# A change to a kernel

A Trainium2 kernel in raw Bass. Each change is traced through the code before it is run; then its result is given, and at the end why.

## The inputs

From the reference program:

~~~python
D_MODEL = 1024
BATCH = 1
SEQ = 512
DEPTH = 2
CHUNK = 64
HGRN_BLOCK = 16
SB_BLOCK = 128
N_EVEN = (DEPTH + 1) // 2
N_ODD = DEPTH // 2
A_HEADS = 4
A_DK = 128
A_DV = 128
A_QK = A_HEADS * A_DK
A_V = A_HEADS * A_DV
B_HEADS = 4
B_HD = 128
B_WIDTH = B_HEADS * B_HD
P_EVEN = 2 * A_QK + 2 * A_V + 3 * B_WIDTH
MIX_EVEN = A_V + B_WIDTH
C_HEADS = 8
C_DQK = 64
C_DV = 128
C_QK = C_HEADS * C_DQK
C_V = C_HEADS * C_DV
C_CONV = 4
P_ODD = 2 * C_QK + 2 * C_V + 2 * C_HEADS
FFN_DIM = 2816
FFN_CONV = 3
EPS = 1e-6
DEPTH_2 = 1
HEAD_DIM = 64
N_HEADS = D_MODEL // HEAD_DIM
N_HEADS_A = N_HEADS // 2
N_HEADS_B = N_HEADS - N_HEADS_A
DILATED_CONFIGS = ((128, 1), (512, 4), (2048, 16))
BLOCK = 128
KV_RANK = D_MODEL // 8
IDX_HEADS = 8
IDX_DIM = 64
IDX_SCALE = (IDX_HEADS * IDX_DIM) ** -0.5
TOPK_MAX = 256
D_FF = -(-8 * D_MODEL // (3 * 256)) * 256
D_IN = sum(SPLITS)
_drawn_inputs = setup_inputs
def setup_inputs(seed=0):
    out = dict(first_inputs(seed))
    for name, value in second_inputs(seed + 1).items():
        if name != "x":
            out[name + "_2"] = value
    return out
def setup_inputs(seed=0):
    import zlib
    import numpy as np
    out = dict(_drawn_inputs(seed))
    spreads = {}
    factors = {'norm_mix_g': 4.187,
     'norm_ffn_g': 4.337,
     'hgrn_norm_g': 7.382,
     'odd_conv_b': 7.48,
     'odd_norm_g': 8.0,
     'ffn_conv_b': 5.152,
     'b_ada_2': 3.361,
     'g_attn_2': 3.771,
     'kv_norm_g_2': 8.0,
     'g_ffn_2': 8.0,
     'g_final_2': 2.791}
    for name, (base, spread) in spreads.items():
        noise = np.random.default_rng([zlib.crc32(name.encode()), seed]).standard_normal(out[name].shape)
        drawn = base * np.exp(spread * noise) if base else spread * noise
        out[name] = jnp.asarray(drawn.astype(out[name].dtype))
    for name, factor in factors.items():
        out[name] = (out[name] * factor).astype(out[name].dtype)
    return out
~~~

## The kernel

This version passes the check below. Parts that the changes do not touch are left out, as marked.

~~~python
from contextlib import ExitStack
import numpy as np
import concourse.bass as bass
from concourse import mybir
F32 = mybir.dt.float32
F32R = mybir.dt.float32r
U8 = mybir.dt.uint8
ALU = mybir.AluOpType
ACT = mybir.ActivationFunctionType
ds = bass.ds
P = 128
D = 1024
T = 512
KT = D // P
NTB = T // P
FF = 2816
FT = FF // P
EPS = 1e-6
CHUNK = 1024
RAW = 2
SPL = 4
TRI = sum(T - P * i for i in range(NTB))
NEG = -1e30
TAKEN = -3e38
TOPK = min(256, T // 4)
# ... lines 26 to 29 left out
COL = {}
NCOL = 0
for _name, _n in COLS:
    COL[_name] = NCOL
    NCOL += _n
# ... lines 35 to 41 stand in the diff
_g = (1, 1, 1, 1)
for _name, _n, _u in PHASES:
    N0[_name], G0[_name] = NCHUNK, _g
    NCHUNK += _n
    _g = tuple(a + b for a, b in zip(_g, _u))
ADA_EARLY = 16
ADA_SLOTS = 4
WARM = (2, 4, 4, 8)
DOWN = (8, 8, 6)
OFF_I = [0, 512, 1024, 896]
OFF_J = [896, 1024, 512, 0]
BANK_I = [(0, 0), (1, 0), (2, 0), (1, 384)]
BANK_J = [(1, 384), (2, 0), (1, 0), (0, 0)]
def slopes():
# ... lines 56 to 66 stand in the diff
NCONST = 0
for _name, _n in CONST:
    CST[_name] = NCONST
    NCONST += _n
NMASK = 11
def constants():
    p = np.arange(128)[:, None]
    f = np.arange(128)[None, :]
    c = np.zeros((128, NCONST), np.float32)
    c[:, CST["ident"]:][:, :128] = (p == f)
    c[:, CST["ones"]:][:, :128] = 1.0
    c[:, CST["neg_incl"]:][:, :128] = -(p >= f).astype(np.float32)
# ... lines 79 to 81 left out
    u = np.arange(512)[None, :]
    dist = p + 384 - u
    c[:, CST["dist"]:][:, :512] = dist
    mult = (dist >= 0) * ((dist <= 128).astype(int) + (dist % 4 == 0) + (dist % 16 == 0))
    c[:, CST["logmult"]:][:, :512] = np.where(mult > 0, np.log(np.maximum(mult, 1)), NEG)
# ... lines 87 to 99 left out
class Link:
# ... lines 101 to 106 left out
    def inside(self, i, per):
        self.base = self.n
        self.n = self.base + i * per
    def left(self, count, per):
        self.n = self.base + count * per
def build(nc, x_in, wstream, adastream, c_in, cols_in, const_in, mask_in, gatew_in, wiw_in, wuk_in, wuv_in, out):
    with ExitStack() as ctx:
        def sem(name):
            return ctx.enter_context(nc.semaphore(name))
        def sb(name, shape, dt=F32, where=ctx):
            return where.enter_context(nc.sbuf_tensor(name, shape, dt))
# ... lines 118 to 121 left out
        ada_raw = sb("ada_raw", [P, ADA_SLOTS, CHUNK])
        cols = sb("cols", [P, NCOL])
        cact = sb("c_act", [P, 2, D])
# ... lines 125 to 133 left out
        rms = sb("rms", [P, 32])
        rst = sb("rstd", [P, 32])
        work = sb("work", [P, 4, T])
        G = [ctx.enter_context(nc.psum_tensor(f"gemm{i}", [P, T], F32)) for i in range(4)]
        M = [ctx.enter_context(nc.psum_tensor(f"mix{i}", [P, T], F32)) for i in range(4)]
        normps = M[2]
        rstdps = M[3]
        def const(name, n=128, rows=P):
            return cst[0:rows, CST[name]:CST[name] + n]
        def col(name, i=0, n=1):
            return cols[:, ds(COL[name] + i, n)]
        with ExitStack() as r:
            Hhi = sb("h_hi", [P, KT, T], F32R, r)
            Hlo = sb("h_lo", [P, KT, T], F32R, r)
# ... lines 148 to 164 left out
        with ExitStack() as r:
            sb("o_over_h", [P, 2 * KT * T], F32, r)
            NUM = ada_raw[:].rearrange("p s (a t) -> p (s a) t", t=T)
            OE = sb("o_e", [P, 2, TRI], F32, r)
            OW = sb("o_w", [P, 2, TRI], F32, r)
# ... lines 170 to 185 left out
                GF = sb("o_gf", [8, T], F32, gates)
            with ExitStack() as gates:
                GMR = sb("o_gm_hilo", [PAIR, T], F32R, gates)
                GIR = sb("o_gi_hilo", [PAIR, T], F32R, gates)
        with ExitStack() as r:
# ... lines 191 to 215 stand in the diff
        mask_loaded = sem("mask_loaded")
        c_loaded = [sem(f"c_loaded{m}") for m in range(2)]
        small_loaded = sem("small_loaded")
        raw_loaded = [sem(f"raw_loaded{i}") for i in range(RAW)]
        ada_first = [sem(f"ada_first{i}") for i in range(KT)]
# ... lines 221 to 226 left out
        pe_done = sem("pe_done")
        gfree = [sem(f"gemm_free{i}") for i in range(4)]
# ... lines 229 to 237 left out
        hhi_ready = sem("h_hi_tiles")
        h_ready = sem("h_tiles")
# ... lines 240 to 247 left out
        def sig(name):
            if name not in S:
                S[name] = sem(name)
            return S[name]
# ... lines 252 to 257 left out
        def _(sp):
            for m in range(2):
                sp.dma_start(X[:, 2 * m:2 * m + 2, :], x_in[:, 2 * m:2 * m + 2, :]).then_inc(x_loaded[m], 16)
            def ada(a, slot):
                sp.wait_ge(ada_used, a - ADA_SLOTS + 1)
                sp.dma_start(ada_raw[:, slot, :], adastream[ds(a, 1)].rearrange("a p n -> p (a n)")).then_inc(ada_loaded[slot], 16)
            def weights(n, slot, wait):
                if wait:
                    sp.wait_ge(w_split, n - RAW + 1)
                sp.dma_start(raw[:, slot, :], wstream[ds(n, 1)].rearrange("a p n -> p (a n)")).then_inc(raw_loaded[slot], 16)
# ... lines 268 to 287 left out
            sp.wait_ge(h_ready, KT * 5)
            ahead(34, 45, 25)
            first = 4 * 45 + 2 * RAW
# ... lines 291 to 320 left out
        def _(pe):
# ... lines 322 to 325 left out
            def tile_chunk(n, s, bank, uses):
                pe.wait_ge(w_split, n + 1)
                pe.wait_ge(gfree[bank], uses)
                for k in range(KT):
                    mm = three(G[bank][:], whi[s][:, k * P:(k + 1) * P], wlo[s][:, k * P:(k + 1) * P],
                               Hhi[:, k, :], Hlo[:, k, :], k == 0, k == KT - 1)
                mm.then_inc(pe_done, 1)
            def token_body(n, s0, uses, between=None):
                for u in range(4):
                    if u and between is not None:
                        between(u)
                    s = (s0 + u) % SPL
                    pe.wait_ge(w_split, n + u + 1)
                    for j in range(NTB):
                        if u == 0:
                            pe.wait_ge(gfree[j], uses[j])
                        for kk in range(2):
                            k = 2 * u + kk
                            a, b = Hhi[:, k, j * P:(j + 1) * P], Hlo[:, k, j * P:(j + 1) * P]
                            wh, wl = whi[s][:, kk * T:(kk + 1) * T], wlo[s][:, kk * T:(kk + 1) * T]
                            pe.matmul(G[j][:], a, wh, start=(k == 0), stop=False)
                            pe.matmul(G[j][:], a, wl, start=False, stop=False)
                            mm = pe.matmul(G[j][:], b, wh, start=False, stop=(k == KT - 1))
                    mm.then_inc(pe_done, 1)
# ... lines 350 to 364 left out
            def tiles(phase, bodies, done=0, wide=2):
                if done == 0 and phase in FILL:
                    first_tiles(phase, FILL[phase], wide)
                    for u in range(wide, 4):
                        tile_chunk(N0[phase] + u, (N0[phase] + u) % SPL, u, G0[phase][u])
                    first = 1
                else:
                    first = 0
                if bodies > first:
                    with pe.Fori(first, bodies) as i:
                        for u in range(4):
                            tile_chunk(4 * i + N0[phase] + 4 * done + u, (N0[phase] + u) % SPL, u, i + G0[phase][u] + done)
# ... lines 377 to 435 left out
            def stick_z(h):
                bk = G if h % 2 == 0 else M
# ... lines 438 to 448 left out
            def stick_r(h):
                bk = G if h % 2 == 0 else M
# ... lines 451 to 460 left out
            def stick_o(h):
                bk = G if h % 2 == 0 else M
# ... lines 463 to 468 left out
            def level(L):
                bk = M
# ... lines 471 to 560 left out
            def mscores(h):
                rows = slice(64 * (h % 2), 64 * (h % 2) + 64)
# ... lines 563 to 643 left out
            def index_logits(h):
                rows = slice(64 * (h % 2), 64 * (h % 2) + 64)
                bk = M if h % 2 else G
                if h == 0:
                    for u in range(4):
                        pe.wait_ge(gfree[u], G0["attn_in"][u])
# ... lines 650 to 652 left out
                if h >= 2:
                    pe.wait_ge(sig("ix_relu"), h - 1)
                for j in range(NTB):
                    b, o = BANK_J[j]
                    mm = pe.matmul(bk[b][:, o:o + P * (j + 1)], T2[rows, h // 2, j * P:(j + 1) * P], T2[rows, 4, 0:P * (j + 1)],
# ... lines 658 to 661 left out
            for j in range(NTB):
                mm = pe.transpose(M[3][:, 8 * j:8 * j + 8], wirow[:, j * P:(j + 1) * P], const("ident")[0:8, 0:8])
            mm.then_inc(sig("wi_t"), 1)
            for h in range(1, 8):
                index_logits(h)
            pe.wait_ge(sig("ckv_sq"), 1)
            pe.wait_ge(sig("ix_relu"), 8)
# ... lines 669 to 754 stand in the diff
            down("down2", 2)
            norm(6)
        @block.vector
        def _(dve):
            link = Link(dve, dve_step)
            diags = [0]
            def product_sum(w, c, start, total):
                dve.tensor_tensor_reduce(w, w, c, 1.0, start, ALU.mult, ALU.add, total).then_inc(ada_used, 1)
            def ada_chunks(q, turn, us, c):
                if us[0] == 0:
                    dve.wait_ge(mod_added, q - 3)
                for u in us:
                    dve.wait_ge(ada_loaded[u], 16 * turn + 16)
                    product_sum(ada_raw[:, u, :], c, 0.0, modsum[:, u:u + 1])
                if us[-1] == 3:
                    dve.wait_ge(ada_used, 4 * q + 4)
                    dve.tensor_tensor(modv[:, ds(4 * q, 4)], modsum[:], cols[:, ds(4 * q + COL["ada_b"], 4)], ALU.add).then_inc(mod_added, 1)
            C1, C2 = cact[:, 0, :], cact[:, 1, :]
            def residual(n, m, bank, gate):
                dve.wait_ge(pe_done, n + 1)
                dve.scalar_tensor_tensor(out=X[:, ds(m, 1), :].rearrange("p a t -> p (a t)"), in0=G[bank][:], scalar=modv[:, ds(gate + m, 1)],
                                         in1=X[:, ds(m, 1), :].rearrange("p a t -> p (a t)"), op0=ALU.mult, op1=ALU.add).then_inc(gfree[bank], 1)
            def add_square(r, m, slot, first):
# ... lines 778 to 794 left out
            def norm(r, fill, g, shift_scale, first_gain=None):
# ... lines 796 to 816 left out
                def low(k):
                    dve.wait_ge(hhi_ready, KT * fill + k + 1)
                    b = shift_scale[0] + k
                    dve.scalar_tensor_tensor(out=Hlo[:, k, :], in0=work[:, k % 4, :], scalar=modv[:, b:b + 1],
                                             in1=Hhi[:, k, :].bitcast(F32), op0=ALU.add, op1=ALU.subtract).then_inc(h_ready, 1)
# ... lines 822 to 827 left out
            for bank in range(4):
                dve.memset(rms[:, bank:bank + 1], 0.0).then_inc(gfree[bank], 1)
# ... lines 830 to 863 left out
            def stick_p(h):
                bk = G if h % 2 == 0 else M
# ... lines 866 to 876 left out
                    ins = dve.tensor_tensor(PP[:, h % 2, o], PP[:, h % 2, o], const("after"), ALU.mult)
# ... lines 878 to 900 left out
            def copies(L):
                bk = M
# ... lines 903 to 931 left out
                    ins = dve.tensor_scalar(work[:, h, j * P:(j + 1) * P], const("ident"), rst[:, 4 * h + j:4 * h + j + 1], None, ALU.mult)
# ... lines 933 to 1085 left out
            def mweight_sum(h):
# ... lines 1087 to 1091 left out
                dve.tensor_tensor(total[:, 3 * P:T], total[:, 3 * P:T], w[:, OFF_I[3]:OFF_I[3] + P], ALU.add).then_inc(sig("mwsum"), 1)
# ... lines 1093 to 1097 left out
            def variances(turn, heads):
                dve.wait_ge(sig("mabs"), turn)
# ... lines 1100 to 1102 left out
                dve.tensor_tensor(GB[:], GB[:], M[2][0:8, :], ALU.add).then_inc(sig("mvar"), 1)
            def inverses(turn, pair):
                dve.wait_ge(sig("mrms"), turn)
                link(dve.reciprocal(GM[:], GA[:]))
                pair_rows(pair, GM[:]).then_inc(sig("minv"), 1)
            def normed_head(h):
                dve.wait_ge(sig("minv_bc"), h + 1)
                dve.wait_ge(sig("my"), h + 1)
                if h >= 4:
                    dve.wait_ge(h_ready, KT * 4 + h - 3)
                dve.tensor_tensor(work[:, h % 4, :], NUM[:, h, :], M[1 + 2 * (h % 2)][:], ALU.mult).then_inc(sig("mixo"), 1)
# ... lines 1114 to 1144 left out
            normed_x(4, col("final_g", 0, 8), bank=M[1], done=True)
            dve.wait_ge(small_loaded, 112)
            dve.tensor_copy(wi_hi[:], wi_f[:]).then_inc(sig("wi_hi"), 1)
            dve.wait_ge(sig("wi_hi"), 1)
            dve.tensor_tensor(wi_lo[:], wi_f[:], wi_hi[:].bitcast(F32), ALU.subtract).then_inc(sig("wi_split"), 1)
            def seg(j, n=None):
                return slice(OFF_J[j], OFF_J[j] + (P * (j + 1) if n is None else n))
            dve.wait_ge(sig("wi_ready"), 1)
            for h in range(8):
                dve.wait_ge(sig("ix_relu"), h + 1)
                if h >= 1:
                    dve.wait_ge(sig("ix_add"), h)
# ... lines 1157 to 1165 stand in the diff
            rms_n[0] += 1
            inverse_rms(4, rms_n[0])
            spread(0)
            for j in range(NTB):
# ... lines 1170 to 1242 stand in the diff
            norm(6, 8, col("g_ffn", 0, 8), (120, 128))
            ffn("ffn2", 2, None)
            down("down2", 6, 136)
            normed_x(7, col("g_final", 0, 8))
        @block.scalar
        def _(act):
# ... lines 1249 to 1251 left out
            def square(m, slot):
                act.activation(sqt[:, slot, :], X[:, ds(m, 1), :].rearrange("p a t -> p (a t)"), ACT.Square).then_inc(sq_ready, 1)
            def norm(r, fill, shift, table=None):
                nrm[0] += 1
                act.wait_ge(norm_sum, nrm[0])
                act.activation(rms[:, 0:4], normps[:, 0:4], ACT.Sqrt, bias=col("eps"), scale=1.0 / D).then_inc(rms_ready, 1)
# ... lines 1258 to 1260 left out
            def high_tiles(shift):
                for k in range(KT):
                    act.wait_ge(t_ready, scaled[0] + k + 1)
                    act.activation(Hhi[:, k, :], work[:, k % 4, :], ACT.Identity, bias=modv[:, shift + k:shift + k + 1]).then_inc(hhi_ready, 1)
                scaled[0] += KT
            act.dma_start(cact[:, 0, :], c_in[:, 0, :]).then_inc(c_loaded[0], 16)
# ... lines 1267 to 1269 left out
            act.dma_start(cols[:], cols_in).then_inc(cols_loaded, 16)
# ... lines 1271 to 1273 left out
            act.dma_start(cact[:, 1, :], c_in[:, 1, :]).then_inc(c_loaded[1], 16)
            act.wait_ge(c_loaded[0], 16)
            act.activation(cact[:, 0, :], cact[:, 0, :], ACT.Silu).then_inc(cact_ready, 1)
# ... lines 1277 to 1286 left out
            act.activation(rms[:, 0:4], normps[:, 0:4], ACT.Sqrt, bias=col("eps"), scale=1.0 / D).then_inc(rms_ready, 1)
            for k in range(KT):
                act.wait_ge(sig("first_gain"), k + 1)
                act.wait_ge(sig("first_scaled"), k + 1)
                if k >= 4:
                    act.wait_ge(h_ready, k - 3)
                link(act.activation(work[:, k % 4, :], XN[:, k, :], ACT.Identity, scale=acol[:, k:k + 1], bias=modv[:, k:k + 1]))
                act.activation(Hhi[:, k, :], work[:, k % 4, :], ACT.Copy).then_inc(hhi_ready, 1)
            act.wait_ge(c_loaded[1], 16)
            act.activation(cact[:, 1, :], cact[:, 1, :], ACT.Silu).then_inc(cact_ready, 1)
            def empty(c, tile, scale=1.0):
                act.wait_ge(pe_done, N0["even_in"] + c + 1)
                act.activation(PT[:, tile, :], G[c % 4][:], ACT.Copy, scale=scale).then_inc(gfree[c % 4], 1)
            for c in range(8):
                empty(c, 8 + c)
            for u in range(4):
                act.wait_ge(gfree[u], G0["even_in"][u] + 2)
# ... lines 1304 to 1306 left out
            act.activation(rms[:, 30:31], cols[:, 0:1], ACT.Copy).then_inc(sig("lvl_qk"), 1)
            act.activation(KP[:], KK[:], ACT.Copy).then_inc(sig("kp_init"), 1)
# ... lines 1309 to 1312 left out
            for u in range(4):
                act.wait_ge(gfree[u], G0["even_in"][u] + 3)
# ... lines 1315 to 1319 left out
            def stick_soft(h):
                bk = G if h % 2 == 0 else M
# ... lines 1322 to 1330 left out
            def stick_weights(h):
                bk = G if h % 2 == 0 else M
# ... lines 1333 to 1373 left out
            def squares(r, phase, gain=None):
                act.preload_act_table(ACT.Sqrt)
                with act.Fori(0, 2) as i:
                    for u in range(4):
# ... lines 1378 to 1380 left out
                        if gain is not None:
                            act.wait_ge(gsq_added, 4 * i + u + 1)
                            act.activation(work[:, u % 2, :], X[:, ds(4 * i + u, 1), :].rearrange("p a t -> p (a t)"), ACT.Square,
                                           scale=cols[:, ds(4 * i + gain + u, 1)]).then_inc(gsq_ready, 1)
            squares(1, "even_out")
            norm(1, 2, 24, ACT.Gelu_apprx_tanh)
            def ffn(phase, f, taps, bias):
                with act.Fori(0, 11) as i:
                    for jj in range(2):
# ... lines 1390 to 1393 left out
                        if taps is not None:
                            act.activation(y, G[2 * jj][:], ACT.Identity, bias=cols[:, ds(j + bias, 1)],
                                           scale=cols[:, ds(j + taps + 2 * FT, 1)]).then_inc(y_ready, 1)
# ... lines 1397 to 1411 left out
            with act.Fori(0, 2) as i:
                for u in range(4):
# ... lines 1414 to 1416 left out
                    act.activation(y, G[u][:], ACT.Identity, bias=cols[:, ds(c + COL["oconv_b"], 1)],
                                   scale=cols[:, ds(c + COL["oconv_w"] + 24, 1)]).then_inc(sig("oy"), 1)
# ... lines 1419 to 1429 left out
            act.activation(GE[:], GE[:], ACT.Ln, bias=1.0).then_inc(sig("gate_soft"), 1)
            act.wait_ge(sig("gate_m"), 1)
            act.activation(GE[:], GE[:], ACT.Exp, scale=-1.0).then_inc(sig("gate_scans"), 1)
            with act.Fori(0, 2) as i:
                act.wait_ge(pe_done, 4 * i + N0["odd_in"] + 12)
                for j in range(4):
                    act.activation(OV[:, j, ds(512 * i, 512)], G[j][:], ACT.Copy).then_inc(gfree[j], 1)
            def decays(h):
                act.wait_ge(sig("mexpo"), h + 1)
                act.activation(OE[:, h % 2, :], OE[:, h % 2, :], ACT.Exp).then_inc(sig("mexp"), 1)
            def numerators(h):
# ... lines 1441 to 1444 left out
                act.activation(NUM[:, h, :], G[3][:], ACT.Copy).then_inc(sig("mnum"), 1)
            def gate_out(c):
                act.wait_ge(pe_done, N0["odd_in"] + 16 + c + 1)
# ... lines 1448 to 1451 left out
            def roots(turn):
                act.wait_ge(sig("mvar"), turn)
                act.activation(GA[:], GB[:], ACT.Sqrt, scale=1.0 / P).then_inc(sig("mrms"), 1)
            def head_high(h):
                act.wait_ge(sig("mixo"), h + 1)
                act.activation(Hhi[:, h, :], work[:, h % 4, :], ACT.Copy).then_inc(hhi_ready, 1)
# ... lines 1458 to 1477 left out
            act.wait_ge(pe_done, N0["idx_in"])
            act.dma_start(wi_f[:], wiw_in).then_inc(small_loaded, 16)
            act.dma_start(DL[:], const_in[:, CST["dist"]:CST["dist"] + 1024]).then_inc(small_loaded, 16)
            act.dma_start(wuk[:], wuk_in).then_inc(small_loaded, 16)
            act.dma_start(wuv[:], wuv_in).then_inc(small_loaded, 16)
            def root():
                nrm[0] += 1
                act.wait_ge(norm_sum, nrm[0])
                act.activation(rms[:, 0:4], normps[:, 0:4], ACT.Sqrt, bias=col("eps"), scale=1.0 / D).then_inc(rms_ready, 1)
            root()
            act.wait_ge(sig("second_mean"), 1)
            act.activation(rms[:, 8:12], rst[:, 4:8], ACT.Sqrt, bias=col("eps"), scale=1.0 / D).then_inc(rms_ready, 1)
            high_tiles(96)
            for c in range(6):
                act.wait_ge(pe_done, N0["idx_in"] + c + 1)
                if c == 5:
                    link(act.activation(sqt[:, 0, :], G[1][:], ACT.Square))
                act.activation(T2[:, c, :], G[c % 4][:], ACT.Copy).then_inc(gfree[c % 4], 1)
            act.activation(rms[:, 30:31], cols[:, 0:1], ACT.Copy).then_inc(sig("ckv_sq"), 1)
            act.wait_ge(sig("wi_mm"), 1)
            act.activation(wirow, M[0][0:8, :], ACT.Copy, scale=IDX_SCALE).then_inc(sig("wi_rows"), 1)
            act.wait_ge(sig("wi_t"), 1)
            act.activation(wi[:], M[3][:, 0:32], ACT.Copy).then_inc(sig("wi_ready"), 1)
            for h in range(8):
                bk = M if h % 2 else G
# ... lines 1503 to 1568 stand in the diff
            squares(6, "down2")
            root()
    return nc
def tile_chunks(w):
    m = w.shape[1] // 128
    return w.reshape(8, 128, m, 128).transpose(2, 1, 0, 3).reshape(m, 128, 1024)
def token_chunks(w):
    g = w.shape[1] // 512
    return w.reshape(4, 2, 128, g, 512).transpose(3, 0, 2, 1, 4).reshape(4 * g, 128, 1024)
def down_chunks(w):
    t = w.reshape(FT, 128, 8, 128).transpose(2, 1, 0, 3)
    out = np.zeros((8, 3, 128, 8, 128), w.dtype)
    out[:, 0], out[:, 1], out[:, 2, :, :6] = t[:, :, 0:8], t[:, :, 8:16], t[:, :, 16:22]
    return out.reshape(24, 128, 1024)
def pair_tiles(w):
    return w.reshape(D, 2, FT, 128).transpose(0, 2, 1, 3).reshape(D, 2 * FF)
def prepare(i):
    w = i["even_w_in"][0]
    qa, fa, ia, ga, qb, kb, vb = [w[:, 512 * n:512 * n + 512] for n in range(7)]
    o = i["odd_w_in"][0]
    b = i["w_in_2"][0]
    b_qa, b_ka, b_va, b_qb = [b[:, 512 * n:512 * n + 512] for n in range(4)]
    ckv, qi, ki, wi = b[:, 2048:2176], b[:, 2176:2688], b[:, 2688:2752], b[:, 2752:2760]
    chunks = [tile_chunks(np.concatenate([qa, fa, ga, qb, kb], 1)), token_chunks(np.concatenate([ia, vb], 1)),
# ... lines 1593 to 1599 stand in the diff
    def ada(a):
        return a.T.reshape(48, 128, 1024)
    adastream = np.concatenate([ada(i["ada_w"][0]), ada(i["ada_w"][1]), ada(i["w_ada_2"][0])], 0)
    adastream[0:16] = adastream[0:16].reshape(2, 8, 128, 1024).transpose(1, 0, 2, 3).reshape(16, 128, 1024)
    crow = np.stack([i["c"].reshape(1024), i["c_2"].reshape(1024)])
    cols = np.zeros((128, NCOL), np.float32)
    def put(name, v):
        v = np.asarray(v, np.float32).reshape(-1, 128).T
        cols[:, COL[name]:COL[name] + v.shape[1]] = v
    put("ada_b", np.concatenate([i["ada_b"].reshape(-1), i["b_ada_2"].reshape(-1)]))
# ... lines 1610 to 1613 left out
    cols[:, COL["eps"]] = EPS
    cols[0:8, COL["gate_b"]] = i["odd_gate_b"][0, 0:8]
    cols[0:8, COL["gate_b"] + 1] = i["odd_gate_b"][0, 8:16]
    c, m = constants()
    def small(w_):
        n = w_.shape[1]
        return np.ascontiguousarray(w_.reshape(8, 128, n).transpose(1, 0, 2).reshape(128, 8 * n))
    gates = np.zeros((D, GW), o.dtype)
    gates[:, 0:8], gates[:, 32:40] = o[:, 3072:3080], o[:, 3080:3088]
    return {
# ... lines 1624 to 1631 stand in the diff
    from concourse.bass_utils import run_bass_kernel_spmd
    nc = bacc.Bacc("TRN2", target_bir_lowering=False, num_devices=1, dynamic_dma_scratch_size=2048)
    arrays = prepare({name: np.asarray(value) for name, value in inputs.items()})
    args = {name: nc.dram_tensor(name, a.shape, mybir.dt.from_np(a.dtype), kind="ExternalInput").ap() for name, a in arrays.items()}
    out = nc.dram_tensor("out", (P, KT, T), F32, kind="ExternalOutput").ap()
    build(nc, out=out, **args)
    result = run_bass_kernel_spmd(nc, [arrays], core_ids=[0]).results[0]["out"]
    return np.ascontiguousarray(result.transpose(1, 0, 2).reshape(D, T).T.reshape(1, T, D))
~~~

## The check

Each version is built for the chip and then run in the instruction-level simulator with its race detector on. The run must end, and the outputs must be finite and agree with the reference within bounds. A version can fail by a data race, a semaphore race, a deadlock, NaN or inf, wrong values, a read of memory that it has not written, or a refusal by the build. The simulator fills memory that was never written with NaN and refuses most reads of bytes that still belong to an earlier tile.

## Change 1, to the kernel above

~~~diff
--- before.py
+++ after.py
@@ -35,7 +35,7 @@
 PHASES = [("even_in", 28, (7, 7, 7, 7)), ("even_out", 8, (2, 2, 2, 2)), ("ffn0", 44, (11, 11, 11, 11)),
           ("down0", 24, (2, 2, 2, 2)), ("odd_in", 24, (4, 4, 4, 4)), ("odd_out", 8, (2, 2, 2, 2)),
           ("ffn1", 44, (11, 11, 11, 11)), ("down1", 24, (2, 2, 2, 2)), ("idx_in", 6, (2, 2, 1, 1)),
-          ("attn_in", 16, (4, 4, 4, 4)), ("attn_out", 8, (2, 2, 2, 2)), ("ffn2", 44, (11, 11, 11, 11)),
+          ("attn_in", 16, (5, 5, 3, 3)), ("attn_out", 8, (2, 2, 2, 2)), ("ffn2", 44, (11, 11, 11, 11)),
           ("down2", 24, (2, 2, 2, 2))]
 N0, G0 = {}, {}
 NCHUNK = 0
@@ -56,11 +56,14 @@
     s = 2.0 ** (-8.0 * (np.arange(N_HEADS, dtype=np.float32) + 1.0) / N_HEADS)
     return [float(v) for v in s[0::2]], [float(v) for v in s[1::2]]
 SLOPE_A, SLOPE_B = slopes()
-QLI = [0, 1, 2, 3, 4, 6, 7, 8]
+PAIR_J = [[(1, 384), (2, 0), (1, 0), (0, 0)], [(4, 384), (2, 256), (4, 0), (3, 0)]]
+SCORE_ORDER = [(0, 3), (1, 3), (0, 1), (1, 2), (0, 2), (1, 1), (0, 0), (1, 0)]
+PIECES = [((0, 0, 0),), ((0, 1, 0), (0, 3, 384)), ((1, 0, 0),), ((1, 1, 0), (1, 3, 384)), ((0, 2, 0), (1, 2, 256))]
 IDX_SCALE = 512.0 ** -0.5
 GW = 40
 PAIR = 40
 EARLY_HEADS = 6
+EARLY_ROUNDS = 6
 CONST = [("ident", 128), ("ones", 128), ("neg_incl", 128), ("neg_ones", 128), ("after", 128),
          ("neg", 128), ("zero", 128), ("dist", 512), ("logmult", 512), ("sel", 1024), ("selcol", 64)]
 CST = {}
@@ -191,25 +194,26 @@
             sb("b_over_h", [P, 2 * KT * T], F32, r)
             T2 = sb("b_t2", [P, 18, T], F32, r)
             VA = sb("b_va", [P, NTB, T], F32, r)
-            CT = sb("b_ct", [P, NTB, P], F32, r)
             SC = sb("b_score", [P, TRI], F32, r)
             DL = sb("b_dist", [P, 1024], F32, r)
-            BI = sb("b_bias", [P, 2, TRI], F32, r)
-            Z = sb("b_z", [P, 2, TRI], F32, r)
-            PS = sb("b_pt", [P, TRI], F32, r)
-            OL = sb("b_ol", [P, T], F32, r)
+            BI = sb("b_bias", [P, 4, TRI], F32, r)
+            zmem = ada_raw[:].rearrange("p s n -> p (s n)")
+            Z = [zmem[:, TRI * i:TRI * i + TRI] for i in range(3)] + [cact[:].rearrange("p m n -> p (m n)")[:, 0:TRI]]
+            PS = sb("b_pt", [P, 2, TRI], F32, r)
+            VB = work
+            SB5 = M + [G[3]]
             wuk = sb("b_wuk", [P, 4, P], F32, r)
-            wuv = sb("b_wuv", [P, 8, 64], F32, r)
-            wi_f = sb("b_wif", [P, 64], F32, r)
+            wuv = sb("b_wuv", [P, T], F32, r)
+            wi_f = BI[:, 0, 0:64]
             wi_hi = sb("b_wihi", [P, 64], F32R, r)
             wi_lo = sb("b_wilo", [P, 64], F32R, r)
             wi = sb("b_wi", [P, 32], F32, r)
-            wirow = OL[0:8, :]
+            wirow = PS[0:8, 0, 0:T]
             top8 = sb("b_top8", [P, 24], F32, r)
-            mx = sb("b_mx", [P, 8], F32, r)
-            nmx = sb("b_nmx", [P, 8], F32, r)
-            rsm = sb("b_rsm", [P, 8], F32, r)
-            sm = sb("b_sm", [P, 8], F32, r)
+            mx = sb("b_mx", [P, 16], F32, r)
+            nmx = sb("b_nmx", [P, 16], F32, r)
+            rsm = sb("b_rsm", [P, 16], F32, r)
+            sm = sb("b_sm", [P, 16], F32, r)
         const_in_sem = sem("const_loaded")
         x_loaded = [sem(f"x_loaded{m}") for m in range(4)]
         cols_loaded = sem("cols_loaded")
@@ -669,86 +673,76 @@
             for j in range(NTB):
                 mm = pe.matmul(normps[:, j:j + 1], sqt[:, 0, j * P:(j + 1) * P], const("ones")[:, 0:1], start=True, stop=True)
             mm.then_inc(norm_sum, 1)
-            tiles("attn_in", 1)
+            def attn_tiles(first):
+                for u in range(4):
+                    tile_chunk(N0["attn_in"] + first + u, (N0["attn_in"] + u) % SPL, u, G0["attn_in"][u] + first // 4)
+            attn_tiles(0)
             bc[0] += 1
             bcast(rstdps, bc[0])
-            tiles("attn_in", 2, done=1)
-            token_body(N0["attn_in"] + 12, N0["attn_in"] + 12, [g + 3 for g in G0["attn_in"]])
+            attn_tiles(4)
             pe.wait_ge(sig("ckv_n"), 1)
+            for u in range(4):
+                pe.matmul(M[u][:], wuk[:, u, :], T2[:, 5, :], start=True, stop=True).then_inc(sig("kb_mm"), 1)
             for j in range(NTB):
-                mm = pe.transpose(M[1][:, j * P:(j + 1) * P], T2[:, 5, j * P:(j + 1) * P], const("ident"))
-            mm.then_inc(sig("ckv_t"), 1)
-            for h in range(8):
-                rows = slice(64 * (h % 2), 64 * (h % 2) + 64)
-                if h == 0:
-                    pe.wait_ge(gfree[0], G0["attn_out"][0])
-                    pe.wait_ge(gfree[1], G0["attn_out"][1])
+                pe.wait_ge(sig("kb_copied"), j + 1)
+                pe.matmul(M[j][:], T2[:, 5, j * P:(j + 1) * P], wuv[:], start=True, stop=True).then_inc(sig("vb_mm"), 1)
+            token_body(N0["attn_in"] + 8, N0["attn_in"] + 8, [g + 2 for g in G0["attn_in"]])
+            def scores(p):
+                if p == 0:
+                    pe.wait_ge(sig("vb_copied"), 4)
+                    pe.wait_ge(gfree[3], G0["attn_out"][3])
+                else:
+                    if p == 4:
+                        pe.wait_ge(gfree[1], G0["attn_out"][1])
+                    pe.wait_ge(sig("att_z"), 2 * p)
+                q0, k0 = (10, 14) if p < 4 else (6, 0)
+                for a, j in SCORE_ORDER:
+                    rows = slice(64 * a, 64 * a + 64)
+                    b, o = PAIR_J[a][j]
+                    mm = pe.matmul(SB5[b][:, o:o + P * (j + 1)], T2[rows, q0 + p % 4, j * P:(j + 1) * P],
+                                   T2[rows, k0 + p % 4, 0:P * (j + 1)], start=True, stop=True)
+                    if j == 0:
+                        mm.then_inc(sig(f"att_s{a}"), 1)
+            def turn(p, pieces):
+                for c in pieces:
+                    n = 5 * p + c
+                    pe.wait_ge(sig("att_p"), 2 * p + (1 if c < 2 else 2))
+                    if n < 2:
+                        pe.wait_ge(gfree[n], G0["attn_out"][n])
+                    else:
+                        pe.wait_ge(sig("att_c"), n - 1)
+                    for a, i, o in PIECES[c]:
+                        z = Z[(2 * p + a) % 4]
+                        for j in range(i, NTB):
+                            mm = pe.transpose(G[n % 2][:, o + P * (j - i):o + P * (j - i) + P],
+                                              z[:, OFF_J[j] + i * P:OFF_J[j] + (i + 1) * P], const("ident"))
+                    mm.then_inc(sig("att_t"), 1)
+            def values(p):
+                if p == 0:
                     pe.wait_ge(gfree[2], G0["attn_out"][2])
-                    pe.wait_ge(gfree[3], G0["attn_out"][3])
-                if h >= 4:
-                    pe.wait_ge(sig("ql_copied"), h - 3)
-                pe.matmul(G[h % 4][:], wuk[rows, h // 2, :], T2[rows, 6 + h // 2, :], start=True, stop=True).then_inc(sig("ql_mm"), 1)
-            def scores(g):
-                if g == 0:
-                    pe.wait_ge(sig("qa_scaled"), 1)
-                    pe.wait_ge(sig("ckv_tok"), 1)
-                    pe.wait_ge(sig("ql_copied"), 8)
                 else:
-                    pe.wait_ge(sig("att_z"), g)
-                h = g % 8
-                rows = slice(64 * (h % 2), 64 * (h % 2) + 64)
-                for j in range(NTB):
-                    b, o = BANK_J[j]
-                    out_ap = M[b][:, o:o + P * (j + 1)]
-                    if g < 8:
-                        q, k = T2[rows, 10 + h // 2, j * P:(j + 1) * P], T2[rows, 14 + h // 2, 0:P * (j + 1)]
-                    else:
-                        q, k = T2[:, QLI[h], j * P:(j + 1) * P], T2[:, 5, 0:P * (j + 1)]
-                    mm = pe.matmul(out_ap, q, k, start=True, stop=True)
-                mm.then_inc(sig("att_s"), 1)
-            def turn(g):
-                pe.wait_ge(sig("att_p"), g + 1)
-                if g >= 1:
-                    pe.wait_ge(sig("att_c"), g)
+                    pe.wait_ge(h_ready, 56 + p)
+                pe.wait_ge(sig("att_c"), 5 * p + 5)
+                v = VA if p < 4 else VB
                 for i in range(NTB):
-                    b, o = BANK_I[i]
-                    for j in range(i, NTB):
-                        mm = pe.transpose(G[b][:, o + P * (j - i):o + P * (j - i) + P],
-                                          Z[:, g % 2, OFF_J[j] + i * P:OFF_J[j] + (i + 1) * P], const("ident"))
-                mm.then_inc(sig("att_t"), 1)
-            def values(g):
-                pe.wait_ge(sig("att_c"), g + 1)
-                h = g % 8
-                if g < 8:
-                    rows = slice(64 * (h % 2), 64 * (h % 2) + 64)
-                    if h % 2 == 0 and h >= 2:
-                        pe.wait_ge(h_ready, 56 + h // 2)
-                    for i in range(NTB):
-                        mm = pe.matmul(G[3][rows, i * P:T], VA[:, i, 64 * h:64 * h + 64], PS[:, OFF_I[i]:OFF_I[i] + T - P * i],
-                                       start=(i == 0), stop=(i == NTB - 1))
-                else:
-                    if h >= 1:
-                        pe.wait_ge(sig("att_l"), h)
-                    for i in range(NTB):
-                        mm = pe.matmul(M[3][:, i * P:T], CT[:, i, :], PS[:, OFF_I[i]:OFF_I[i] + T - P * i],
-                                       start=(i == 0), stop=(i == NTB - 1))
-                mm.then_inc(sig("att_o"), 1)
-            def unlatent(h):
-                pe.wait_ge(sig("att_l"), h + 1)
-                rows = slice(64 * (h % 2), 64 * (h % 2) + 64)
-                if h % 2 == 0:
-                    pe.wait_ge(h_ready, 56 + 4 + h // 2)
-                pe.matmul(G[3][rows, :], wuv[:, h, :], OL[:], start=True, stop=True).then_inc(sig("att_u"), 1)
+                    for a in range(2):
+                        h = 2 * (p % 4) + a
+                        mm = pe.matmul(G[2][64 * a:64 * a + 64, i * P:T], v[:, i, 64 * h:64 * h + 64],
+                                       PS[:, a, OFF_I[i]:OFF_I[i] + T - P * i], start=(i == 0), stop=(i == NTB - 1))
+                        if i == NTB - 1:
+                            mm.then_inc(sig(f"att_o{a}"), 1)
             scores(0)
+            for u in range(2):
+                tile_chunk(N0["attn_in"] + 12 + u, (N0["attn_in"] + u) % SPL, u, G0["attn_in"][u] + 3)
             scores(1)
-            for g in range(16):
-                turn(g)
-                if g >= 9:
-                    unlatent(g - 9)
-                if g + 2 < 16:
-                    scores(g + 2)
-                values(g)
-            unlatent(7)
+            for u in range(2):
+                tile_chunk(N0["attn_in"] + 14 + u, (N0["attn_in"] + 2 + u) % SPL, u, G0["attn_in"][u] + 4)
+            for p in range(8):
+                turn(p, (0, 1))
+                if p + 2 < 8:
+                    scores(p + 2)
+                turn(p, (2, 3, 4))
+                values(p)
             tiles("attn_out", 2)
             norm(5)
             tiles("ffn2", 11)
@@ -1157,9 +1151,9 @@
                 for j in range(NTB):
                     w = wi[:, 8 * j + h:8 * j + h + 1]
                     if h == 0:
-                        ins = dve.tensor_scalar(SC[:, seg(j)], Z[:, h % 2, seg(j)], w, None, ALU.mult)
+                        ins = dve.tensor_scalar(SC[:, seg(j)], Z[h % 2][:, seg(j)], w, None, ALU.mult)
                     else:
-                        ins = dve.scalar_tensor_tensor(out=SC[:, seg(j)], in0=Z[:, h % 2, seg(j)], scalar=w, in1=SC[:, seg(j)],
+                        ins = dve.scalar_tensor_tensor(out=SC[:, seg(j)], in0=Z[h % 2][:, seg(j)], scalar=w, in1=SC[:, seg(j)],
                                                        op0=ALU.mult, op1=ALU.add)
                 ins.then_inc(sig("ix_add"), 1)
             dve.wait_ge(sig("ix_add"), 8)
@@ -1170,73 +1164,78 @@
                 o = OFF_J[j] + P * j
                 ins = dve.copy_predicated(SC[:, o:o + P], masks[:, 8, :], const("neg"))
             link(ins)
+            def largest(rounds):
+                with dve.Fori(0, rounds) as i:
+                    link.inside(i, 2)
+                    for j in range(1, NTB):
+                        ins = dve.max(top8[:, 8 * j - 8:8 * j], SC[:, seg(j)])
+                    link(ins)
+                    dve.tensor_copy(rms[:, 31:32], cols[:, 0:1])
+                    for j in range(1, NTB):
+                        ins = dve.match_replace(SC[:, seg(j)], top8[:, 8 * j - 8:8 * j], SC[:, seg(j)], TAKEN)
+                    link(ins)
+                link.left(rounds, 2)
+            largest(EARLY_ROUNDS)
             dve.wait_ge(rstd_bc, diags[0])
             link(dve.tensor_tensor(T2[:, 5, :], T2[:, 5, :], rstdps[:], ALU.mult))
             dve.tensor_scalar(T2[:, 5, :], T2[:, 5, :], col("kv_g"), None, ALU.mult).then_inc(sig("ckv_n"), 1)
-            with dve.Fori(0, TOPK // 8) as i:
-                link.inside(i, 2)
-                for j in range(1, NTB):
-                    ins = dve.max(top8[:, 8 * j - 8:8 * j], SC[:, seg(j)])
-                link(ins)
-                dve.tensor_copy(rms[:, 31:32], cols[:, 0:1])
-                for j in range(1, NTB):
-                    ins = dve.match_replace(SC[:, seg(j)], top8[:, 8 * j - 8:8 * j], SC[:, seg(j)], TAKEN)
-                link(ins)
-            link.left(TOPK // 8, 2)
+            largest(TOPK // 8 - EARLY_ROUNDS)
             dve.tensor_scalar(SC[:, seg(0)], SC[:, seg(0)], 0.5 * NEG, NEG, ALU.is_lt, ALU.mult)
             for j in range(1, NTB):
                 ins = dve.tensor_scalar(SC[:, seg(j)], SC[:, seg(j)], 0.5 * TAKEN, NEG, ALU.is_gt, ALU.mult)
             link(ins)
             def bias(g):
                 if g < 8:
-                    dve.scalar_tensor_tensor(out=BI[:, g % 2, 0:T], in0=DL[:, 0:T], scalar=-SLOPE_A[g], in1=DL[:, T:2 * T],
+                    dve.scalar_tensor_tensor(out=BI[:, g % 4, 0:T], in0=DL[:, 0:T], scalar=-SLOPE_A[g], in1=DL[:, T:2 * T],
                                              op0=ALU.mult, op1=ALU.add).then_inc(sig("att_b"), 1)
                 else:
                     for j in range(NTB):
-                        ins = dve.scalar_tensor_tensor(out=BI[:, g % 2, seg(j)], in0=DL[:, 384 - P * j:T], scalar=-SLOPE_B[g - 8],
+                        ins = dve.scalar_tensor_tensor(out=BI[:, g % 4, seg(j)], in0=DL[:, 384 - P * j:T], scalar=-SLOPE_B[g - 8],
                                                        in1=SC[:, seg(j)], op0=ALU.mult, op1=ALU.add)
                     ins.then_inc(sig("att_b"), 1)
             def logits(g):
-                dve.wait_ge(sig("att_s"), g + 1)
+                q = 4 * (g % 4)
+                dve.wait_ge(sig(f"att_s{g % 2}"), g // 2 + 1)
                 dve.wait_ge(sig("att_b"), g + 1)
-                if g >= 2:
-                    dve.wait_ge(sig("att_t"), g - 1)
+                if g >= 4:
+                    dve.wait_ge(sig("att_t"), 5 * (g // 2 - 2) + 5)
                 for j in range(NTB):
-                    b, o = BANK_J[j]
-                    bi = BI[:, g % 2, 384 - P * j:T] if g < 8 else BI[:, g % 2, seg(j)]
-                    ins = dve.tensor_tensor_reduce(Z[:, g % 2, seg(j)], M[b][:, o:o + P * (j + 1)], bi, 1.0, TAKEN, ALU.add, ALU.max,
-                                                   mx[:, 4 * (g % 2) + j:4 * (g % 2) + j + 1])
+                    b, o = PAIR_J[g % 2][j]
+                    bi = BI[:, g % 4, 384 - P * j:T] if g < 8 else BI[:, g % 4, seg(j)]
+                    ins = dve.tensor_tensor_reduce(Z[g % 4][:, seg(j)], SB5[b][:, o:o + P * (j + 1)], bi, 1.0, TAKEN, ALU.add, ALU.max,
+                                                   mx[:, q + j:q + j + 1])
                 ins.then_inc(sig("att_z"), 1)
                 dve.wait_ge(sig("att_z"), g + 1)
-                dve.tensor_scalar(nmx[:, 4 * (g % 2):4 * (g % 2) + 4], mx[:, 4 * (g % 2):4 * (g % 2) + 4], -1.0, None, ALU.mult).then_inc(sig("att_m"), 1)
+                dve.tensor_scalar(nmx[:, q:q + 4], mx[:, q:q + 4], -1.0, None, ALU.mult).then_inc(sig("att_m"), 1)
             def normalise(g):
                 dve.wait_ge(sig("att_e"), g + 1)
-                q = slice(4 * (g % 2), 4 * (g % 2) + 4)
-                link(dve.reciprocal(rsm[:, q], sm[:, q]))
+                q = 4 * (g % 4)
+                link(dve.reciprocal(rsm[:, q:q + 4], sm[:, q:q + 4]))
                 for j in range(NTB):
-                    ins = dve.tensor_scalar(Z[:, g % 2, seg(j)], Z[:, g % 2, seg(j)], rsm[:, 4 * (g % 2) + j:4 * (g % 2) + j + 1], None, ALU.mult)
+                    ins = dve.tensor_scalar(Z[g % 4][:, seg(j)], Z[g % 4][:, seg(j)], rsm[:, q + j:q + j + 1], None, ALU.mult)
                 ins.then_inc(sig("att_p"), 1)
             def pair_low(k):
                 dve.wait_ge(hhi_ready, KT * 7 + k + 1)
-                dve.tensor_tensor(Hlo[:, k, :], G[3][:], Hhi[:, k, :].bitcast(F32), ALU.subtract).then_inc(h_ready, 1)
-            bias(0)
-            bias(1)
+                dve.tensor_tensor(Hlo[:, k, :], G[2][:], Hhi[:, k, :].bitcast(F32), ALU.subtract).then_inc(h_ready, 1)
+            for g in range(4):
+                bias(g)
             logits(0)
-            bias(2)
             logits(1)
-            bias(3)
             normalise(0)
-            for g in range(16):
-                if g % 2 == 0 and 2 <= g <= 8:
-                    pair_low(g // 2 - 1)
-                if g + 1 < 16:
-                    normalise(g + 1)
-                if g % 2 == 0 and g >= 10:
-                    pair_low(g // 2 - 1)
-                if g + 2 < 16:
-                    logits(g + 2)
-                if g + 4 < 16:
-                    bias(g + 4)
+            normalise(1)
+            logits(2)
+            logits(3)
+            for p in range(8):
+                if p + 2 < 8:
+                    bias(2 * p + 4)
+                    bias(2 * p + 5)
+                if p >= 1:
+                    pair_low(p - 1)
+                for a in range(2):
+                    if p + 1 < 8:
+                        normalise(2 * p + 2 + a)
+                    if p + 2 < 8:
+                        logits(2 * p + 4 + a)
             pair_low(7)
             clear_squares()
             residual_tiles("attn_out", 5, 112)
@@ -1503,66 +1502,63 @@
                 act.wait_ge(sig("ix_mm"), h + 1)
                 if h >= 2:
                     act.wait_ge(sig("ix_add"), h - 1)
-                act.activation(Z[:, h % 2, 0:512], bk[0][:], ACT.Relu)
-                act.activation(Z[:, h % 2, 512:1024], bk[1][:], ACT.Relu)
-                act.activation(Z[:, h % 2, 1024:TRI], bk[2][:, 0:256], ACT.Relu).then_inc(sig("ix_relu"), 1)
+                act.activation(Z[h % 2][:, 0:512], bk[0][:], ACT.Relu)
+                act.activation(Z[h % 2][:, 512:1024], bk[1][:], ACT.Relu)
+                act.activation(Z[h % 2][:, 1024:TRI], bk[2][:, 0:256], ACT.Relu).then_inc(sig("ix_relu"), 1)
             nrm[0] += 1
             act.wait_ge(norm_sum, nrm[0])
             act.activation(rms[:, 0:4], normps[:, 0:4], ACT.Sqrt, bias=col("eps"), scale=1.0 / P).then_inc(rms_ready, 1)
-            with act.Fori(0, 3) as i:
-                for u in range(4):
-                    act.wait_ge(pe_done, 4 * i + N0["attn_in"] + u + 1)
-                    act.activation(T2[:, ds(4 * i + 6 + u, 1), :].rearrange("p a t -> p (a t)"), G[u][:], ACT.Copy).then_inc(gfree[u], 1)
-            act.wait_ge(pe_done, N0["attn_in"] + 16)
+            def evict(chunk, bank, tile, scale=1.0):
+                act.wait_ge(pe_done, N0["attn_in"] + chunk + 1)
+                act.activation(T2[:, tile, :], G[bank][:], ACT.Copy, scale=scale).then_inc(gfree[bank], 1)
+            for u in range(4):
+                evict(u, u, 10 + u, 0.125)
+            for u in range(4):
+                evict(4 + u, u, 14 + u)
+            for u in range(4):
+                act.wait_ge(sig("kb_mm"), u + 1)
+                act.activation(T2[:, u, :], M[u][:], ACT.Copy).then_inc(sig("kb_copied"), 1)
+            for j in range(NTB):
+                act.wait_ge(sig("vb_mm"), j + 1)
+                act.activation(VB[:, j, :], M[j][:], ACT.Copy).then_inc(sig("vb_copied"), 1)
+            act.wait_ge(pe_done, N0["attn_in"] + 12)
             for j in range(4):
                 act.activation(VA[:, j, :], G[j][:], ACT.Copy).then_inc(gfree[j], 1)
-            for u in range(4):
-                act.wait_ge(gfree[u], G0["attn_out"][u])
-            act.activation(T2[:, 10:14, :], T2[:, 10:14, :], ACT.Copy, scale=0.125).then_inc(sig("qa_scaled"), 1)
-            act.wait_ge(sig("ckv_t"), 1)
-            act.activation(CT[:].rearrange("p j r -> p (j r)"), M[1][:], ACT.Copy).then_inc(sig("ckv_tok"), 1)
-            for h in range(8):
-                act.wait_ge(sig("ql_mm"), h + 1)
-                act.activation(T2[:, QLI[h], :], G[h % 4][:], ACT.Copy, scale=0.125).then_inc(sig("ql_copied"), 1)
             def exps(g):
                 act.wait_ge(sig("att_m"), g + 1)
                 for j in range(NTB):
                     o = slice(OFF_J[j], OFF_J[j] + P * (j + 1))
-                    q = 4 * (g % 2) + j
-                    ins = act.activation(Z[:, g % 2, o], Z[:, g % 2, o], ACT.Exp, bias=nmx[:, q:q + 1], accum_out=sm[:, q:q + 1])
+                    q = 4 * (g % 4) + j
+                    ins = act.activation(Z[g % 4][:, o], Z[g % 4][:, o], ACT.Exp, bias=nmx[:, q:q + 1], accum_out=sm[:, q:q + 1])
                 ins.then_inc(sig("att_e"), 1)
-            def copy_turned(g):
-                act.wait_ge(sig("att_t"), g + 1)
-                if g >= 1:
-                    act.wait_ge(sig("att_o"), g)
-                act.activation(PS[:, 0:512], G[0][:], ACT.Copy)
-                act.activation(PS[:, 512:1024], G[1][:], ACT.Copy)
-                act.activation(PS[:, 1024:TRI], G[2][:, 0:256], ACT.Copy).then_inc(sig("att_c"), 1)
-            def latent_out(h):
-                act.wait_ge(sig("att_o"), 8 + h + 1)
-                if h >= 1:
-                    act.wait_ge(sig("att_u"), h)
-                act.activation(OL[:], M[3][:], ACT.Copy).then_inc(sig("att_l"), 1)
+            def copy_turned(p):
+                if p >= 1:
+                    act.wait_ge(sig("att_o0"), p)
+                    act.wait_ge(sig("att_o1"), p)
+                for c in range(5):
+                    n = 5 * p + c
+                    act.wait_ge(sig("att_t"), n + 1)
+                    if c < 4:
+                        dst = PS[:, c // 2, 512 * (c % 2):512 * (c % 2) + 512]
+                        ins = act.activation(dst, G[n % 2][:], ACT.Copy)
+                    else:
+                        ins = act.activation(PS[:, :, 1024:TRI], G[n % 2][:].rearrange("p (a t) -> p a t", a=2), ACT.Copy)
+                    ins.then_inc(sig("att_c"), 1)
             def pair_high(k):
-                if k < 4:
-                    act.wait_ge(sig("att_o"), 2 * k + 2)
-                else:
-                    act.wait_ge(sig("att_u"), 2 * (k - 4) + 2)
-                act.activation(Hhi[:, k, :], G[3][:], ACT.Copy).then_inc(hhi_ready, 1)
+                act.wait_ge(sig("att_o0"), k + 1)
+                act.wait_ge(sig("att_o1"), k + 1)
+                act.activation(Hhi[:, k, :], G[2][:], ACT.Copy).then_inc(hhi_ready, 1)
             exps(0)
             exps(1)
-            for g in range(16):
-                if g >= 9:
-                    latent_out(g - 9)
-                if g % 2 == 0 and 2 <= g <= 8:
-                    pair_high(g // 2 - 1)
-                copy_turned(g)
-                if g % 2 == 0 and g >= 10:
-                    pair_high(g // 2 - 1)
-                if g + 2 < 16:
-                    exps(g + 2)
-            latent_out(7)
-            pair_high(7)
+            for u in range(4):
+                evict(12 + u, u % 2, 6 + u, 0.125)
+            for p in range(8):
+                if p + 1 < 8:
+                    exps(2 * p + 2)
+                copy_turned(p)
+                if p + 1 < 8:
+                    exps(2 * p + 3)
+                pair_high(p)
             squares(5, "attn_out")
             norm(5, 8, 120, ACT.Silu)
             ffn("ffn2", 2, None, None)
@@ -1593,7 +1589,7 @@
               tile_chunks(i["even_w_out"][0]), tile_chunks(pair_tiles(i["ffn_w_in"][0])), down_chunks(i["ffn_w_out"][0]),
               tile_chunks(o[:, 0:1024]), token_chunks(o[:, 1024:2048]), tile_chunks(o[:, 2048:3072]),
               tile_chunks(i["odd_w_out"][0]), tile_chunks(pair_tiles(i["ffn_w_in"][1])), down_chunks(i["ffn_w_out"][1]),
-              tile_chunks(np.concatenate([qi, ki, ki, ckv, b_qb, b_qa, b_ka], 1)), token_chunks(b_va),
+              tile_chunks(np.concatenate([qi, ki, ki, ckv, b_qa, b_ka], 1)), token_chunks(b_va), tile_chunks(b_qb),
               tile_chunks(i["w_out_2"][0]), tile_chunks(pair_tiles(i["w_gu_2"][0])), down_chunks(i["w_down_2"][0])]
     wstream = np.concatenate(chunks, 0)
     assert wstream.shape[0] == NCHUNK
@@ -1624,8 +1620,8 @@
         "x_in": np.ascontiguousarray(i["x"][0].T.reshape(8, 128, 512).transpose(1, 0, 2)),
         "wstream": wstream, "adastream": adastream, "c_in": np.ascontiguousarray(np.broadcast_to(crow, (128, 2, 1024))), "cols_in": cols, "const_in": c, "mask_in": m,
         "gatew_in": small(gates), "wiw_in": small(wi),
-        "wuk_in": np.ascontiguousarray(i["w_uk_2"][0].reshape(4, 128, 128).transpose(1, 0, 2)),
-        "wuv_in": np.ascontiguousarray(i["w_uv_2"][0].transpose(1, 0, 2)),
+        "wuk_in": np.ascontiguousarray(i["w_uk_2"][0].reshape(4, 128, 128).transpose(2, 0, 1)),
+        "wuv_in": np.ascontiguousarray(i["w_uv_2"][0].transpose(1, 0, 2).reshape(128, 512)),
     }
 def kernel(**inputs):
     import concourse.bacc as bacc
~~~

### Trace

1. Hunks in order.
- PHASES: attn_in uses become (5,5,3,3).
- Constants: PAIR_J, SCORE_ORDER, PIECES and EARLY_ROUNDS appear; QLI goes.
- Buffers: CT, OL and own Z go. Z[0..2] lie in ada_raw, Z[3] in cact, VB is work, SB5 is M plus G[3]. BI has 4 slots and PS has 2. wi_f sits in BI, wirow in PS.
- PE: K and V are expanded from the latent (kb_mm, vb_mm). Heads go in pairs, and qb chunks 12-15 come late.
- DVE: top-k split 6 + 26, four-slot logits, pair_low from G[2].
- ACT: new evictions, piecewise copy_turned, pair_high from G[2].
- Host: chunk order, wuk_in and wuv_in layouts.

2. Bank counts. Let g be G0["attn_in"][u]. `attn_tiles(0)` waits g and `attn_tiles(4)` waits g+1. token_body waits g+2, and the VA copies make g+3. Chunks 12,13 on banks 0,1 wait g+3, and chunks 14,15 wait g+4. Final counts are g+5,g+5,g+3,g+3, which matches (5,5,3,3). `evict(12 + u, u % 2, 6 + u, 0.125)` names the same banks.

3. Weight slots. Phase sizes give N0 idx_in = 204 and attn_in = 210. Chunks 222,223 use (210+u)%4 = 2,3. Chunks 224,225 use (212+u)%4 = 0,1. Both equal n%4. Host order is qa,ka (210-217), va (218-221), qb (222-225), as consumed. The splitter's lines are left out.

4. Does the new home of Z hold live data? NUM in ada_raw is last read by normed_head, complete at h_ready 40, which SP waits before `ahead(34, 45, 25)`. Group 34 starts at chunk 140, in ffn1, and 45 ends at 184. From turn 25, eleven groups reach turn 35, the last of 144 ada chunks in fours, if the omitted helper pairs them so. Those reads precede the index phase, and later modulation columns need no new load. Z needs 3*1280 = 3840 of 4096, and cact gives 2048 for 1280. First access to Z[2] and Z[3] is a write by logits.

5. wi_f in BI slot 0: the DMA comes after pe_done 204, wi_hi and wi_lo read it, and bias(0) writes much later on DVE, past wi_ready, which follows the split. wirow in PS is consumed by transposes long before copy_turned(0). The DMA completion is covered by `dve.wait_ge(small_loaded, 112)`, and ckv_n carries that on to PE's reads of wuk and wuv.

6. Space: removed CT 512, BI 2560, Z 2560, PS 1280, OL 512, wi_f 64 = 7488 floats. Added BI 5120 and PS 2560, plus 32 in the small ones. Net is 224 floats, 896 bytes. The region sums to 30712 floats = 122848 bytes. Several resident declarations are left out, so the total cannot be formed.

7. Latent expansion. wuk is now [r, pair, hd], so `matmul(M[u], wuk[:, u, :], T2[:, 5, :])` gives K[hd, t]. wuv is [r, 64h+d], and lhsT T2[:,5,jP..] gives V[t, 64h+d]. M[3] held rstdps, read by DVE before ckv_n; M[2] held normps, read before rms_ready. Overwriting M[j] waits kb_copied j+1. T2[:,0:4] held index queries, and index logits precede on PE in order, so kb copies are safe. VB overwrites work: tiles there fed Hlo before h_ready, which PE passed earlier; a diagonal kept there would have been read by bcast before vb_mm on the in-order PE.

8. Top-k split: `link.inside` rebases from self.n and `left` sets it to base + count*2. Two calls give 6+26 = 32 rounds, with two link steps counted by the first and not disturbed by the T2 operations between them.

9. Score banks. a=0: j0 M1@384, j1 M2@0, j2 M1@0, j3 M0. a=1: j0 G3@384, j1 M2@256, j2 G3@0, j3 M3. M2 is shared. DVE begins a=0 at att_s0, raised by (0,0), which follows (1,1) in SCORE_ORDER. Only (1,0), into G3, is outstanding. No PE-DVE conflict in M2.

10. Can two row tiles write M2 together? Rows 0-63 carry (0,3) 512 then (0,1) 256 columns, ending near 768. Rows 64-127 carry (1,3) 512 then (1,2) 384, so (1,1) starts near 896. MATMULs also start and complete in program order, and (0,2) stands between. By the same column counts the M2 writes do not meet. The Trainium skill says different row tiles in one bank need separation, and here spacing rather than a semaphore supplies it; some risk stays.

11. Values: G[2][64a:64a+64] with K=128 are different column tiles and different quadrants. The Trainium skill's PSUM page says zero regions are per bank × quadrant, so interleaving a=0 and a=1 groups leaves each intact. i=0 covers all 512 columns.

12. Pieces. n=5p+c, bank n%2, wait att_c n-1 means piece n-2 copied. OFF_I = 0,512,1024,896: c=0 fills 0:512, c=1 fills 512:896 plus 896:1024, and c=4 packs both i=2 blocks to `PS[:, :, 1024:TRI]`. c<2 uses only head a=0, hence att_p 2p+1 suffices.

13. Run p=0. DVE does logits 0,1, normalise 0,1, logits 2,3. ACT does exps 0,1 then evict 12-15. PE: scores(0), chunks 12,13, scores(1) at att_z 2, then 14,15 after evict 12,13, which need only att_m 2. ACT exps(2) needs logits(2): ready. turn c=0,1, scores(2) at att_z 4, remaining pieces with copies. logits(4) waits att_t 5. exps(3) follows copy_turned(0), and normalise(3) follows logits(4), whose inputs do not need it. No cycle.

14. Middle, p=3: logits(10) waits att_t 20, and scores(5) waits att_z 10, from logits 8,9 in the p=2 trip. values(3) waits h_ready 59, from pair_low(2) at DVE's p=3 start, which needs pair_high(2), ahead of anything PE's values(3) gates. copy_turned(3) waits att_o 3. scores(4) at p=2 takes q tile 6, evicted before gfree[1] reached its final count, and k tile 0, covered by kb_copied 4.

15. Last: p=7 has att_p 16, att_c 40, h_ready 63. attn_out bank counts are already met, so what protects the banks? G0,G1 by att_c 40, G3 by att_z 16 through att_p 16. G2 is third in tile order, and with wide=2 comes after the full contraction of chunks 0,1 needs all h_ready, including pair_low(7); first_tiles' body is unseen.

16. Small slots: nmx[q] for g is rewritten after normalise(g-4) waited att_e. sm[q] is rewritten by exps(g) only after att_m g+1, later on DVE than normalise(g-4). BI slot g%4 is rewritten after logits(g-4), in which DVE itself waits for att_z. Hhi[0] is overwritten by pair_high(0) after att_o, behind chunk 15's reads on PE.

17. No fault is found. The riskiest new access is the shared M2 bank, closed by `SCORE_ORDER` placing (1,1) before (0,0) and by the `att_z` 2p wait; the 896-byte growth is the other risk. The forecast is that it passes.

Verdict before the run: it passes the check (chance of passing: 83 in 100).

### Result

The version failed with a data race.

~~~text
PsumBankConflict: PSUM bank conflict (core 0): PE WRITE(mix2) and the earlier PE WRITE(mix2) both use PSUM bank 6, partitions 0-31, and nothing orders them: the earlier instruction is PE instruction #5846 and engine PE is only synchronized with PE instructions through #5843. PSUM collision: two Tensor Engine matmuls from different row tiles (stationary operands at SBUF partitions 0 and 64, tiling mode 64x128) write the same PSUM bank quadrant (partitions 0-127 and 0-127) without ordering. The PE array runs different row tiles of one tiling mode concurrently; on trn2 this is NRT error 1004 (PSUM_COLLISION) at 4 or more fp32 columns per matmul and silently wrong sums at 1-2 columns.
Prior Instruction I-4672 :  PE Matmult out=[dt.float32@mix2_set:[[512, 128], [1, 256]]] in=[dt.float32@b_t2_set+7168:[[9216, 64], [1, 256]], dt.float32@b_t2_set+5248:[[9216, 64], [1, 128]]] start_tensor_calc=True stop_tensor_calc=True tile_size=(64, 128) tile_position=(0, 0) 
Current Instruction I-4675 :  PE Matmult out=[dt.float32@mix2_set+256:[[512, 128], [1, 256]]] in=[dt.float32@b_t2_set+596992:[[9216, 64], [1, 256]], dt.float32@b_t2_set+595072:[[9216, 64], [1, 128]]] start_tensor_calc=True stop_tensor_calc=True tile_size=(64, 128) tile_position=(64, 0) 
~~~

## Trying a fix

The message pairs two PE writes of mix2, which is M[2]. The earlier one, I-4672, writes columns 0-255 from T2 offset 5248 = 10*512+128 at tile position (0, 0): it is (0, 1) of scores(0). The current one, I-4675, writes from +256 at position (64, 0): it is (1, 1). `PAIR_J` puts head 0's `(2, 0)` and head 1's `(2, 256)` in one bank, and `SCORE_ORDER` leaves only (1, 2) and (0, 2) between them, with no wait. Step 10 took spacing and in-order completion as separation, but row tiles run concurrently. A repair must make (1, 1) wait for (0, 1) to complete. Issuing all of head 0 first and waiting on `att_s0` would let DVE read M[2] during (1, 1), so a separate semaphore is needed. No other bank of `PAIR_J` mixes the heads.

~~~diff
--- before.py
+++ after.py
@@ -700,8 +700,12 @@
                     rows = slice(64 * a, 64 * a + 64)
                     b, o = PAIR_J[a][j]
+                    if (a, j) == (1, 1):
+                        pe.wait_ge(sig("att_shared"), p + 1)
                     mm = pe.matmul(SB5[b][:, o:o + P * (j + 1)], T2[rows, q0 + p % 4, j * P:(j + 1) * P],
                                    T2[rows, k0 + p % 4, 0:P * (j + 1)], start=True, stop=True)
                     if j == 0:
                         mm.then_inc(sig(f"att_s{a}"), 1)
+                    elif (a, j) == (0, 1):
+                        mm.then_inc(sig("att_shared"), 1)
             def turn(p, pieces):
                 for c in pieces:
~~~

Each pair raises att_shared once, from (0, 1), and PE waits for p + 1 before (1, 1), so the wait is met by an earlier PE instruction and cannot deadlock. The next pair's (0, 1) already follows (1, 1) through att_s1 and att_z. The change retired nine printed semaphore names and added eight, so one more returns to the old count. Later faults in the turned pieces or the values may have been hidden, which is the main risk. Chance of passing: 85 in 100.

The patched version passed the check.

The run confirms that one completion wait between (0, 1) and (1, 1) cures the fault; the patched version was not run on a chip. "so a separate semaphore is needed" is too strong: `att_s0`, raised by (0, 1) as well and waited for at doubled counts, would also serve. No other printed place needs the same mend.

## Why change 1 failed

The deciding rule is in the message and in the Trainium skill's PSUM page: writes from different row tiles of one tiling mode to one bank quadrant need an order from software. The page measured error 1004 on trn2 for overlapping writes of this kind; whether these two overlap on a chip was not run. Before the change, `scores(g)` waited for `att_z` g, so DVE had read one head's scores before the next head's were written.

The trace in hindsight. Step 10 found the exact pair and then dismissed it: "By the same column counts the M2 writes do not meet." Streamed columns, 768 against 896, are an estimate of time and not an order. The intervening (0, 2) is in row tile 0 and orders nothing for row tile 64, and in-order start and completion of matmuls still leave the two free to overlap.

Step 17 then cited `att_z` 2p and the place of (1, 1) before (0, 0). The first orders pair p against pair p-1; the second, with step 9's argument, protects DVE's read. Neither separates the two writes inside a pair, which is what the patched version adds.

Steps 1 and 8 also miscount. `TOPK = min(256, T // 4)` is 128, so `TOPK // 8` is 16 and the split is 6 + 10, not 6 + 26 = 32. This does not affect the failure.

To carry over. When a change issues matmuls in different row tiles, as K=64 matmuls at partitions 0 and 64 are, list the PSUM bank and quadrants of each output. Any two from different row tiles of one tiling mode that share a bank quadrant need the later one ordered after the earlier one's completion, by a wait of PE on it, through another engine's waits, or by an explicit drain. Streamed column counts and program order do not replace that wait.
